# A change to a kernel

A Trainium2 kernel in Tile. Each change is traced through the code before it is run; then its result is given, and at the end why.

## The inputs

From the reference program:

~~~python
D_MODEL = 1024
BATCH = 1
SEQ = 2048
DEPTH = 1
GRID_W = 64
CTX_LEN = 256
D_MIX = D_MODEL
D_ATTN = D_MIX // 2
D_POOL = D_MIX - D_ATTN
MLA_HEADS = 4
QK_NOPE_DIM = 128
QK_ROPE_DIM = 64
QK_HEAD_DIM = QK_NOPE_DIM + QK_ROPE_DIM
V_HEAD_DIM = D_ATTN // MLA_HEADS
Q_LORA_RANK = 256
KV_LORA_RANK = 128
ROPE_AXIS_DIM = QK_ROPE_DIM // 2
ROPE_BASE = 10000.0
POOL_WINDOWS = (2, 4, 8, 16)
POOL_GROUPS = len(POOL_WINDOWS)
POOL_GROUP_DIM = D_POOL // POOL_GROUPS
Q_BLOCK = 128
NORM_EPS = 1e-6
OFF_CQ = 0
OFF_CKV = OFF_CQ + Q_LORA_RANK
OFF_KR = OFF_CKV + KV_LORA_RANK
OFF_GA = OFF_KR + QK_ROPE_DIM
OFF_PIN = OFF_GA + D_ATTN
OFF_GP = OFF_PIN + D_POOL
D_IN_PROJ = OFF_GP + D_POOL
kernel_name = "hymba_mla_pool_adaln_prefix"
_drawn_inputs = setup_inputs
def setup_inputs(seed: int = 0) -> dict:
    key = jax.random.key(seed)
    ks = jax.random.split(key, 20)
    f32 = jnp.float32
    nrm = lambda k, shape, s: jax.random.normal(k, shape, f32) * s
    return {
        "x": nrm(ks[0], (BATCH, SEQ, D_MODEL), 1.0),
        "c": nrm(ks[1], (BATCH, D_MODEL), 1.0),
        "ctx": nrm(ks[2], (BATCH, CTX_LEN, D_MODEL), 1.0),
        "c_ctx": nrm(ks[3], (D_MODEL,), 1.0),
        "w_mod": nrm(ks[4], (DEPTH, D_MODEL, 3 * D_MODEL), 0.5 * D_MODEL ** -0.5),
        "b_mod": nrm(ks[5], (DEPTH, 3 * D_MODEL), 0.02),
        "norm_g": 1.0 + nrm(ks[6], (DEPTH, D_MODEL), 0.1),
        "w_in": nrm(ks[7], (DEPTH, D_MODEL, D_IN_PROJ), D_MODEL ** -0.5),
        "q_lora_g": 1.0 + nrm(ks[8], (DEPTH, Q_LORA_RANK), 0.1),
        "w_uq": nrm(ks[9], (DEPTH, Q_LORA_RANK, MLA_HEADS * QK_HEAD_DIM), Q_LORA_RANK ** -0.5),
        "kv_lora_g": 1.0 + nrm(ks[10], (DEPTH, KV_LORA_RANK), 0.1),
        "w_ukv": nrm(ks[11], (DEPTH, KV_LORA_RANK, MLA_HEADS * (QK_NOPE_DIM + V_HEAD_DIM)), KV_LORA_RANK ** -0.5),
        "q_norm_g": 1.0 + nrm(ks[12], (DEPTH, QK_HEAD_DIM), 0.1),
        "k_norm_g": 1.0 + nrm(ks[13], (DEPTH, QK_HEAD_DIM), 0.1),
        "w_pool": nrm(ks[14], (DEPTH, POOL_GROUPS, POOL_GROUP_DIM, POOL_GROUP_DIM), POOL_GROUP_DIM ** -0.5),
        "pool_scale": 1.0 + nrm(ks[15], (DEPTH, D_POOL), 0.1),
        "w_out": nrm(ks[16], (DEPTH, D_MIX, D_MODEL), D_MIX ** -0.5),
    }
def setup_inputs(seed=0):
    import zlib
    import numpy as np
    out = dict(_drawn_inputs(seed))
    spreads = {}
    factors = {'ctx': 8.0,
     'c_ctx': 8.0,
     'b_mod': 5.518,
     'norm_g': 2.944,
     'q_lora_g': 8.0,
     'w_uq': 4.885,
     'kv_lora_g': 8.0,
     'q_norm_g': 8.0,
     'k_norm_g': 8.0,
     'pool_scale': 4.402}
    for name, (base, spread) in spreads.items():
        noise = np.random.default_rng([zlib.crc32(name.encode()), seed]).standard_normal(out[name].shape)
        drawn = base * np.exp(spread * noise) if base else spread * noise
        out[name] = __import__('jax').numpy.asarray(drawn.astype(out[name].dtype))
    for name, factor in factors.items():
        out[name] = (out[name] * factor).astype(out[name].dtype)
    return out
~~~

## The kernel

This version passes the check below. Parts that the changes do not touch are left out, as marked.

~~~python
from contextlib import ExitStack
import concourse.bass as bass
import concourse.tile as tile
from concourse import mybir
from concourse.masks import make_identity
from concourse._compat import with_exitstack
F32 = mybir.dt.float32
F32R = mybir.dt.float32r
F16 = mybir.dt.float16
AF = mybir.ActivationFunctionType
ALU = mybir.AluOpType
AX = mybir.AxisListType
S, L, D = 2048, 256, 1024
KT = D // 128
H = 4
DN, DR, DV = 128, 64, 128
DQK = DN + DR
QR = 256
NTOK = 448
HB = 256
NKEY = L + S
NJ = NKEY // 128
EPS = 1e-6
SCALE = DQK ** -0.5
KW = 1536
QKG, VG, PG = 2.0 ** 11, 2.0 ** 12, 15.0
LN2 = 0.6931471805599453
BUFS = {"W": 5, "B": 8, "M": 6, "T": 10, "U": 5}
STARTUP = "X0 N0 L0 K0 X1 A0 N1 B0 L1 C0 A1 D0 L2 E0 B1 K1 L3 G0 A2 E1 G1 C1 D1 B2 C2 A3 B3 E2 K2 F0 G2 R0 C3 K3 D2 E3 R1 R2 D3 G3 R3"
KPS = (8, 4, 0, 3)
LO_POOL = ((1, 0), (1, 1))
WLO_POOL = (0, 3)
TOK_ORDER = [(hf, k) for hf in (0, 1, "c", 2, 3, 4, 5, 6, 7) for k in range(2)]
TOK_STEPS = (0, 1, 5, 9, 14, 18, 27, 29, 30, 42, 48, 52, 55, 58, 63, 69, 72, 76)
AT = (0, 0, 2, 4, 6)
X_AT = {0: "c", 11: 2}
PROD_AT = {"c": (6, 2), 2: (16, 1), 4: (35, 3), 6: (54, 1)}
GATE_AT = (25, 3)
TW_AT = (3, 2)
KV_AT = 79
Q_AT = 87
ATT_AT = 88
ATT_N = 2
ATT_MAX = 18
LAG = 28
LAG_END, LAG_LAST = 28, 22
K_PF = (3, 5)
WO_AT = (1, 3, 5, 7, 11, 12, 13, 14)
BR_AT = 15
CHUNKS = ((0, 512), (512, 512), (1024, 512), (1536, 512), (2048, 256))
G_A, G_PIN, G_P = 448, 960, 1472
@with_exitstack
def tile_hybrid_block(ctx: ExitStack, tc: tile.TileContext, x, c, cx, c_ctx, w_mod, b_mod, norm_g,
                      w_in, q_lora_g, w_uq, kv_lora_g, w_ukv, q_norm_g, k_norm_g, w_pool,
                      pool_scale, w_out, rope_t, edge_t, out):
    nc = tc.nc
    x, cx, out = x[0], cx[0], out[0]
    w_mod, w_in, w_uq, w_ukv, w_pool, w_out = (w[0] for w in (w_mod, w_in, w_uq, w_ukv, w_pool, w_out))
    b_mod, norm_g, q_lora_g, kv_lora_g = b_mod[0], norm_g[0], q_lora_g[0], kv_lora_g[0]
    q_norm_g, k_norm_g, pool_scale, c = q_norm_g[0], k_norm_g[0], pool_scale[0], c[0]
    cst = ctx.enter_context(tc.tile_pool(name="cst", bufs=1))
    sb = ctx.enter_context(tc.tile_pool(name="sb", bufs=1))
    sm = ctx.enter_context(tc.tile_pool(name="sm", bufs=3))
    ps = ctx.enter_context(tc.tile_pool(name="ps", bufs=1, space=bass.MemoryType.PSUM))
    dr = ctx.enter_context(tc.tile_pool(name="dr", bufs=1, space=bass.MemoryType.DRAM))
    PBUFS = {"A": 5, "X": 2, "O": 1}
    uid = [0]
    def nm(s):
        uid[0] += 1
        return f"{s}{uid[0]}"
    def st(tag, shape, dt=F32):
        return sb.tile([128] + list(shape), dt, tag=tag, bufs=BUFS[tag], name=nm(tag))
    def pt(tag, shape=(512,), dt=F32):
        return ps.tile([128, *shape], dt, tag=tag, bufs=PBUFS[tag], name=nm("p" + tag))
    def small(n, tag):
        return sm.tile([128, n], F32, tag=tag, name=nm(tag))
    def split(src, hi, lo, eng=None):
        a = nc.scalar.activation(out=hi, in_=src, func=AF.Copy)
        (eng or nc.vector).tensor_tensor(out=lo, in0=src, in1=hi if hi.dtype == F16 else hi.bitcast(F32),
                                         op=ALU.subtract)
        return a.ins
    def rsqrt_mean(ssq, n, k, tag, gain=1.0):
        t = small(k, tag + "m")
        nc.vector.tensor_scalar(out=t, in0=ssq, scalar1=1.0 / (n * gain * gain), scalar2=EPS / (gain * gain),
                                op0=ALU.mult, op1=ALU.add)
        r = small(k, tag + "r")
        nc.gpsimd.tensor_tensor(out=r, in0=t, in1=nhalf[:, :k], op=ALU.pow)
        return r
    kd = dr.tile([H, 128, 3, NKEY], F16, name="kd")
    vd = dr.tile([128, NJ, 2, 128], F16, name="vd")
    qd = dr.tile([128, H * 4, 512, 2], F16, name="qd")
    qrd = dr.tile([128, 2 * 4, 512, 2], F16, name="qrd")
    gad = dr.tile([H, 128, S], F32, name="gad")
    brd = dr.tile([2, H, 128, S], F32, name="brd")
    gated = dr.tile([D], F32, name="gated")
    rvd = dr.tile([16, 512], F32, name="rvd")
    wd = dr.tile([12, 128, 2, KT, 128], F16, name="wd")
    ident = cst.tile([128, 128], F32, name="ident")
    make_identity(nc, ident)
    ident16 = cst.tile([128, 128], F16, name="ident16")
    nc.vector.tensor_copy(out=ident16, in_=ident)
    nhalf = cst.tile([128, 8], F32, name="nhalf")
    nc.vector.memset(nhalf, -0.5)
    junk = cst.tile([128, D], mybir.dt.bfloat16, name="junk")
    ones = cst.tile([128, 1], F32, name="ones")
    nc.vector.memset(ones, 1.0)
    ones2 = cst.tile([128, 128], F32, name="ones2")
    nc.vector.memset(ones2, 1.0)
    ssw = cst.tile([128, 20], F32, name="ssw")
    scl = cst.tile([128, 16], F32, name="scl")
    unscl = cst.tile([128, 14], F32, name="unscl")
    acs, shs = cst.tile([128, KT, 2], F32, name="acs"), cst.tile([128, KT, 2], F32, name="shs")
    queue = []
    def order(a, b, why):
        tc.add_manual_dep(b, a.name, mybir.DependencyInfo(mybir.DependencyClass.NoSync, mybir.DependencyReason.DATA),
                          reason=why)
    def load(out, in_):
        d = nc.sync.dma_start(out=out, in_=in_)
        if queue:
            if queue[-1] is not None:
                order(queue[-1], d.ins, "order of the first loads")
            queue.append(d.ins)
    queue.append(None)
    def to_cols(vecs, name):
        rows = st("T", [128])
        n = 0
        for v in vecs:
            k = v.shape[0] // 128
            load(out=rows[n:n + k, :], in_=v.rearrange("(a b) -> a b", b=128))
            n += k
        p = pt("X")
        nc.tensor.transpose(p[:, :n], rows[0:n, :], ident[0:n, 0:n])
        col = cst.tile([128, n], F32, name=name)
        nc.vector.tensor_copy(out=col, in_=p[:, :n])
        return col
    ccol = to_cols((c, c_ctx), "ccol")
    sc = cst.tile([128, 16], F32, name="sc")
    nc.scalar.activation(out=sc, in_=ccol, func=AF.Silu)
    half_src = {"c": (cx, 0)}
    for i in range(8):
        half_src[i] = (x, i * HB)
    xt = {}
    def load_x(hf):
        src, t0 = half_src[hf]
        t = st("B", [2, D])
        xt[hf] = t
        for k in range(2):
            load(out=t[:, k], in_=src[t0 + k * 128:t0 + (k + 1) * 128, :])
            ssq = small(1, "xs")
            nc.scalar.activation(out=junk, in_=t[:, k], func=AF.Square, accum_out=ssq)
            r = rsqrt_mean(ssq, D, 1, "x")
            nc.vector.tensor_scalar(out=t[:, k], in0=t[:, k], scalar1=r, scalar2=None, op0=ALU.mult)
    FORDER = [(f, g) for g in range(H) for f in (G_PIN, G_P, G_A)]
    wq = []
    def load_w(n):
        if n >= 24:
            w = st("B", [2, KT, 128], F16)
            nc.sync.dma_start(out=w, in_=wd[n % 12])
            wq.append(w)
            return
        f, g = FORDER[n % 12]
        raw = st("M", [KT, 128])
        load(out=raw, in_=w_in[:, f + g * 128:f + (g + 1) * 128].rearrange("(k p) n -> p k n", p=128))
        if n >= 12:
            w = st("B", [2, KT, 128], F16)
            split16(raw, w[:, 0], w[:, 1], scl[:, n - 12:n - 11])
            nc.sync.dma_start(out=wd[n - 12], in_=w)
        else:
            w = st("B", [2, KT, 128], F32R)
            split(raw, w[:, 0], w[:, 1])
            square(raw, n)
        wq.append(w)
    def scale_of(c, cols, bound=1.0):
        p = pt("X")
        nc.tensor.matmul(p[:, 0:cols.stop - cols.start], lhsT=ones2, rhs=ssw[:, cols], start=True, stop=True)
        t = small(1, "sca")
        nc.vector.reduce_sum(t, p[:, 0:cols.stop - cols.start], axis=AX.X)
        nc.vector.tensor_scalar(out=t, in0=t, scalar1=bound * 2.0 ** -30, scalar2=1e-30, op0=ALU.mult, op1=ALU.add)
        nc.gpsimd.tensor_tensor(out=scl[:, c:c + 1], in0=t, in1=nhalf[:, 0:1], op=ALU.pow)
    def unscale(c, a, b):
        nc.vector.tensor_tensor(out=unscl[:, c:c + 1], in0=scl[:, a:a + 1], in1=scl[:, b:b + 1], op=ALU.mult)
        nc.vector.reciprocal(out=unscl[:, c:c + 1], in_=unscl[:, c:c + 1])
    def split16(src, hi, lo, scale):
        nc.scalar.activation(out=hi, in_=src, func=AF.Copy, scale=scale)
        nc.vector.scalar_tensor_tensor(out=lo, in0=src, scalar=scale, in1=hi, op0=ALU.mult, op1=ALU.subtract)
    def square(src, c, scale=1.0):
        n = 1
        for k in src.shape[1:]:
            n *= k
        o = junk[:, 0:n]
        if len(src.shape) == 3:
            o = o.rearrange("p (a b) -> p a b", a=src.shape[1])
        nc.scalar.activation(out=o, in_=src, func=AF.Square, scale=scale, accum_out=ssw[:, c:c + 1])
    def feature_scales():
        p = pt("X")
        nc.tensor.matmul(p[:, 0:12], lhsT=ones2, rhs=ssw[:, 0:12], start=True, stop=True)
        t = cst.tile([128, 12], F32, name="fsc")
        nc.vector.tensor_scalar(out=t, in0=p[:, 0:12], scalar1=2.0 ** -30, scalar2=1e-30, op0=ALU.mult, op1=ALU.add)
        nc.gpsimd.tensor_tensor(out=scl[:, 0:12], in0=t, in1=nhalf[:, 0:1].broadcast_to([128, 12]), op=ALU.pow)
        nc.vector.tensor_scalar(out=unscl[:, 0:12], in0=scl[:, 0:12], scalar1=scl[:, 13:14], scalar2=None, op0=ALU.mult)
        nc.vector.reciprocal(out=unscl[:, 0:12], in_=unscl[:, 0:12])
    def mod_scale(si):
        for i, v in enumerate((ac, shc)):
            square(v[:, :, si], 16 + 2 * si + i, (32.0, 1.0)[i])
        scale_of(13 + si, slice(16 + 2 * si, 18 + 2 * si), 2.0)
        for o, v in ((acs, ac), (shs, shc)):
            nc.vector.tensor_scalar(out=o[:, :, si], in0=v[:, :, si], scalar1=scl[:, 13 + si:14 + si], scalar2=None,
                                    op0=ALU.mult)
    wt16 = []
# ... lines 210 to 229 left out
    def load_wtok(kk):
        raw = st("M", [2, NTOK])
        load(out=raw, in_=w_in[kk * 256:(kk + 1) * 256, 0:NTOK].rearrange("(k p) n -> p k n", p=128))
        k0 = kk % 2 * 2
        split(raw, wtok[0][kk // 2][:, k0:k0 + 2, :], wtok[1][kk // 2][:, k0:k0 + 2, :],
              nc.gpsimd if kk in WLO_POOL else None)
    scv = sc.rearrange("p (s k) -> p k s", k=KT)
    modc = cst.tile([128, 4, 4, 2], F32, name="modc")
    ac, shc = cst.tile([128, KT, 2], F32, name="ac"), cst.tile([128, KT, 2], F32, name="shc")
# ... lines 239 to 243 left out
    def produce(t, hf, k2):
# ... lines 245 to 248 left out
        for kk in range(2):
            for k in range(2):
                kt = k2 * 2 + kk
                nc.tensor.transpose(pv[:, kk, k * 128:(k + 1) * 128], t[:, k, kt * 128:(kt + 1) * 128], ident)
        h = st("T", [2, HB])
        for kk in range(2):
            kt = k2 * 2 + kk
            g_, s_ = (acs, shs) if hi.dtype == F16 else (ac, shc)
            nc.scalar.activation(out=h[:, kk, :], in_=pv[:, kk, :], func=AF.Identity,
                                 scale=g_[:, kt, si:si + 1], bias=s_[:, kt, si:si + 1])
        split(h, hi[:, k2 * 2:k2 * 2 + 2, :], lo[:, k2 * 2:k2 * 2 + 2, :], nc.gpsimd if (hf, k2) in LO_POOL else None)
    def tok_mm(p, hf, k, kts):
        hi, lo = hT[hf]
        c0 = QR if hf == "c" else 0
        for kt in kts:
            if hi.dtype == F16:
                wh, wl = (wt16[0][:, i, kt, c0:NTOK] for i in range(2))
            else:
                wh, wl = (w[kt // 4][:, kt % 4, c0:NTOK] for w in wtok)
            for n, (a, b) in enumerate(((hi, wh), (hi, wl), (lo, wh))):
                nc.tensor.matmul(p[:, c0:NTOK], lhsT=a[:, kt, k * 128:(k + 1) * 128], rhs=b,
                                 start=(kt == 0 and n == 0), stop=(kt == KT - 1 and n == 2))
    tokp = {}
    wms, accs = {}, {}
# ... lines 273 to 301 left out
    def mod_cols(b, s, mcv):
        sl = slice(2 * b, 2 * b + 2)
        nc.vector.tensor_tensor(out=modc[:, b, :, s], in0=mcv, in1=modc[:, b, :, s], op=ALU.add)
        nc.vector.scalar_tensor_tensor(out=ac[:, sl, s], in0=modc[:, b, 0:2, s], scalar=1.0, in1=normc[:, sl],
                                       op0=ALU.add, op1=ALU.mult)
        nc.vector.tensor_copy(out=shc[:, sl, s], in_=modc[:, b, 2:4, s])
    def mod_sum(b):
# ... lines 309 to 311 left out
        if k0:
            mp = pt("O")
            for k in range(k0):
                nc.tensor.matmul(mp[0:2, :], lhsT=scv[:, k, :], rhs=wm[k // 2][:, k % 2, :], start=(k == 0),
                                 stop=(k == k0 - 1))
            mrow = st("T", [512])
            nc.scalar.copy(out=mrow[0:2, :], in_=mp[0:2, :])
        for i in range(4):
            if k0:
                nc.tensor.matmul(mcv[:, i, :], lhsT=mrow[0:2, i * 128:(i + 1) * 128], rhs=ident[0:2, 0:2],
                                 start=True, stop=(k0 == KT))
            if k0 < KT:
                nc.tensor.matmul(mcv[:, i, 0:1], lhsT=accs[b][:, i * 128:(i + 1) * 128], rhs=ones,
                                 start=(k0 == 0), stop=True)
        for i, o in ((0, 8), (1, 0)):
# ... lines 327 to 335 left out
    def ctx_cols():
        for b in range(4):
            if KPS[b] < KT:
                mc = pt("X")
                for i in range(4):
                    nc.tensor.matmul(mc[:, i:i + 1], lhsT=accx[b // 2][:, b % 2, i * 128:(i + 1) * 128], rhs=ones,
                                     start=True, stop=True)
                mod_cols(b, 1, mc[:, 0:4])
            yield
    def vec_cols(n):
        nonlocal normc, bmc, qlc, kvlc, psc, qkc
        if n:
            col = to_cols((q_lora_g, kv_lora_g, q_norm_g[0:128], k_norm_g[0:128], pool_scale), "col2")
            qlc, kvlc, qkc, psc = col[:, 0:2], col[:, 2:3], col[:, 3:5], col[:, 5:9]
        else:
            col = to_cols((norm_g, b_mod[0:2 * D]), "col")
            normc, bmc = col[:, 0:8], col[:, 8:24]
    def first_tok(b, hf):
        for k in range(2):
            if b == 0:
                tokp[hf, k] = pt("A")
            tok_mm(tokp[hf, k], hf, k, (2 * b, 2 * b + 1))
# ... lines 358 to 382 left out
    act = {"L": mod_load, "X": load_x, "N": vec_cols, "K": load_wtok, "F": load_w, "R": load_rest,
           "A": lambda b: KPS[b] < KT and mod_sums(b), "B": mod_sum,
           "C": lambda b: produce(xt[0], 0, b), "E": lambda b: produce(xt[1], 1, b),
           "D": lambda b: first_tok(b, 0), "G": lambda b: first_tok(b, 1)}
# ... lines 387 to 390 left out
    edge = cst.tile([128, 4, 16], F32, name="edge")
    nc.sync.dma_start(out=edge, in_=edge_t.partition_broadcast(128))
    gr = cst.tile([128, 2, 2, DR], F32, name="gr")
# ... lines 394 to 406 left out
    gmx = cst.tile([128, 2, 4], F32, name="gmx")
    nc.vector.tensor_reduce(out=gmx, in_=gpm.rearrange("p s (a b) -> p s a b", a=4), op=ALU.max, axis=AX.X)
    gm = cst.tile([128, 8], F32, name="gm")
# ... lines 410 to 420 left out
    gqk = cst.tile([128, 1], F32, name="gqk")
# ... lines 422 to 424 left out
    def prod(hf):
        if hf not in xt:
            load_x(hf)
        t = xt.pop(hf)
        hw = st("B", [2, KT, HB], F16)
        hT[hf] = (hw[:, 0], hw[:, 1])
        for k2 in range(KT // 2):
            produce(t, hf, k2)
            yield
    def tok(hf, k):
        is_c = hf == "c"
        c0 = QR if is_c else 0
        j = k if is_c else 2 + hf * 2 + k
        n16 = j - 2
# ... lines 439 to 444 left out
        if hT[hf][0].dtype == F16:
            nc.scalar.activation(out=u[:, c0:NTOK], in_=p[:, c0:NTOK], func=AF.Copy,
                                 scale=unscl[:, 12 + is_c:13 + is_c])
        else:
            nc.scalar.copy(out=u[:, c0:NTOK], in_=p[:, c0:NTOK])
        yield
        if not is_c:
            cs = st("U", [2, DR])
            nc.sync.dma_start(out=cs, in_=rope_t[hf * 2 + k])
# ... lines 454 to 457 left out
        for i, (a, b) in enumerate(((0, 256), (256, 384), (384, 448))):
            if i or not is_c:
                nc.scalar.activation(out=junk[:, a:b], in_=u[:, a:b], func=AF.Square, accum_out=ssq[:, i:i + 1])
        rkv = rsqrt_mean(ssq[:, 1:2], 128, 1, "kv")
        nc.vector.tensor_scalar(out=u[:, 256:384], in0=u[:, 256:384], scalar1=rkv, scalar2=None, op0=ALU.mult)
        kr = sm.tile([128, DR], F32, tag="krp", bufs=2, name=nm("kr"))
        if is_c:
            nc.gpsimd.tensor_tensor(out=kr, in0=u[:, 384:448], in1=kg, op=ALU.mult)
        else:
            rq = rsqrt_mean(ssq[:, 0:1], QR, 1, "cq")
            nc.vector.tensor_scalar(out=u[:, 0:256], in0=u[:, 0:256], scalar1=rq, scalar2=None, op0=ALU.mult)
            kr2 = sm.tile([128, DR], F32, tag="krq", bufs=2, name=nm("kr2"))
# ... lines 470 to 476 left out
        yield
        first = 2 if is_c else 0
        tp = pt("X")
        for i in range(first, 3):
            nc.tensor.transpose(tp[:, i * 128:(i + 1) * 128], u[:, i * 128:(i + 1) * 128], ident)
        lh, ll = st("T", [3, 128], F32R), st("T", [3, 128], F32R)
        tv = tp[:, 0:384].rearrange("p (i n) -> p i n", i=3)
        split(tv[:, first:], lh[:, first:], ll[:, first:])
        yield
        vp = st("T", [2, 128], F16)
# ... lines 487 to 491 left out
        for n, (a, w) in enumerate(((lh, 0), (lh, 1), (ll, 0))):
            nc.tensor.matmul(kp, lhsT=a[:, 2, :], rhs=uk[w], start=(n == 0), stop=(n == 2))
        k4 = kp.rearrange("p (h n) -> p h n", h=H)
        sk = small(H, "sk")
# ... lines 496 to 506 left out
        ksl = slice(j * 128, (j + 1) * 128)
        if not is_c:
            qs = st("M", [H, DQK])
            qsf = qs.rearrange("p h n -> p (h n)")
            sqq = small(H, "sq")
            for b in range(2):
                qp = pt("A")
                n = 0
                for i in range(2):
                    for a, w in ((lh, 0), (lh, 1), (ll, 0)):
                        nc.tensor.matmul(qp[:, 0:384], lhsT=a[:, i, :], rhs=uq[w][:, i, b * 384:(b + 1) * 384],
                                         start=(n == 0), stop=(n == 5))
                        n += 1
# ... lines 520 to 537 left out
        for h in range(H):
            nc.tensor.transpose(tp[:, h * 128:(h + 1) * 128], kn[:, h, :], ident)
        kh, kl = st("T", [H, 128], F16), st("T", [H, 128], F16)
        khf, klf = kh.rearrange("p h n -> p (h n)"), kl.rearrange("p h n -> p (h n)")
# ... lines 542 to 546 left out
        for h in range(H):
            nc.tensor.transpose(tk[:, h], krp[:, h].rearrange("p c d -> p (c d)"), ident16)
        rk3 = st("U", [H, 128], F16)
        nc.vector.tensor_copy(out=rk3, in_=tk)
# ... lines 551 to 554 left out
        for h in range(H):
            nc.tensor.transpose(tp[:, h * 128:(h + 1) * 128], qs[:, h, 0:DN], ident)
        qo = st("T", [512, 2], F16)
        split(tp, qo[:, :, 0], qo[:, :, 1])
# ... lines 559 to 561 left out
        for i in range(2):
            nc.tensor.transpose(tp[:, i * 128:(i + 1) * 128],
                                m1[:, 2 * i:2 * i + 2, :].rearrange("p h n -> p (h n)"), ident)
        qro = st("U", [256, 2], F16)
# ... lines 566 to 568 left out
    pinc = cst.tile([128, H, 16], F32, name="pinc")
    nc.vector.memset(pinc, 0.0)
    gpc = cst.tile([128, H, 8], F32, name="gpc")
    nc.vector.memset(gpc, 0.0)
    def feat_mm(n, halves, got):
# ... lines 574 to 579 left out
        for i, hf in enumerate(halves):
            hi, lo = hT[hf]
            m = 0
            for kt in range(KT):
                for a, b in ((0, hi), (0, lo), (1, hi)):
                    nc.tensor.matmul(p[:, i * HB:(i + 1) * HB], lhsT=w[:, a, kt, :], rhs=b[:, kt, :],
                                     start=(m == 0), stop=(m == 23))
                    m += 1
# ... lines 588 to 590 left out
    def feat(b):
# ... lines 592 to 597 left out
        for g in range(H):
# ... lines 599 to 632 left out
            nc.scalar.activation(out=gp[:, 8:520], in_=got.pop(), func=AF.Silu, scale=un[1])
            if not last:
                nc.gpsimd.tensor_copy(out=gpc[:, g, :], in_=gp[:, 512:520])
            yield
# ... lines 637 to 641 left out
            while n0 < e:
                n1 = e if e - n0 <= 512 else n0 + 260
                pp = pt("O")
                for n, (w, r) in enumerate(((wph, ph), (wph, pl), (wpl, ph))):
                    nc.tensor.matmul(pp[:, 0:n1 - n0], lhsT=w[:, g, :], rhs=r[:, n0:n1],
                                     start=(n == 0), stop=(n == 2))
                bo = st("T", [512])
# ... lines 649 to 653 left out
    def gate_row():
# ... lines 655 to 668 left out
        for n in range(2):
            p = pt("X")
            nc.tensor.matmul(p[0:1, :], lhsT=ones, rhs=acc[:, n * 512:(n + 1) * 512], start=True, stop=True)
            nc.vector.tensor_tensor(out=g[0:1, n * 512:(n + 1) * 512], in0=p[0:1, :],
                                    in1=bm[0:1, n * 512:(n + 1) * 512], op=ALU.add)
        nc.sync.dma_start(out=gated.unsqueeze(0), in_=g[0:1, :])
    def iter_call(f, *a):
        f(*a)
        yield
    def run(*gens):
        for g in gens:
            for _ in g:
                pass
# ... lines 682 to 703 left out
    K, V, qop = {}, [], {}
    def load_k(h, tiles=(0, 1)):
        for i in tiles:
            n = min(KW, NKEY - i * KW)
            t = st("B", [3, n], F16)
            nc.sync.dma_start(out=t, in_=kd[h, :, :, i * KW:i * KW + n])
            K.setdefault(h, []).append(t)
    wuv = []
    def load_v():
        t = st("B", [NJ, 2, 128], F16)
        nc.sync.dma_start(out=t, in_=vd)
        V.append(t)
        raw, w = st("T", [512]), st("M", [2, 512], F32R)
        nc.sync.dma_start(out=raw.rearrange("p (h n) -> p h n", h=H),
                          in_=w_ukv.rearrange("p (h t n) -> p t h n", h=H, t=2)[:, 1])
        nc.vector.tensor_scalar(out=raw, in0=raw, scalar1=kvlc, scalar2=1.0 / VG, op0=ALU.mult, op1=ALU.mult)
        split(raw, w[:, 0], w[:, 1])
        wuv.append(w)
    def load_q(blk):
        h, qb = blk
        t = st("M", [2, 512, 2], F16)
        r0 = (h % 2) * 64
        nc.sync.dma_start(out=t[:, 0], in_=qd[:, h * 4 + qb])
        for r in (0, 64):
            nc.sync.dma_start(out=t[r:r + 64, 1], in_=qrd[r0:r0 + 64, h // 2 * 4 + qb])
        qop[blk] = t.rearrange("p a (s i x) c -> p a c s i x", s=2, i=2)
    tbuf, pbuf = [], []
    blocks = [(h, qb) for h in range(H) for qb in range(4)]
    NP = 2 * len(blocks)
    TP, RS = {}, {}
    def flat(t):
        return t.rearrange("p a b c d -> p (a b c d)")
    def ksegs(c0, w):
        segs = []
        while w:
            i, o = divmod(c0, KW)
            n = min(w, KW - o)
            segs.append((i, o, n))
            c0, w = c0 + n, w - n
        return segs
    def scores(p, i):
        blk = blocks[p // 2]
        kt, q = K[blk[0]], qop[blk]
        if i == 0:
            if p < 2:
# ... lines 749 to 751 left out
        sp = []
        for n, (c0, w) in enumerate(CHUNKS):
            b = pt("A" if n < 4 else "X")
            s0 = 0
            for ki, o, sn in ksegs(c0, w):
                for m, (a, c, kc) in enumerate(((0, 0, 0), (0, 0, 1), (0, 1, 0), (1, 0, 2), (1, 1, 2))):
                    nc.tensor.matmul(b[:, s0:s0 + sn], lhsT=q[:, a, c, p % 2, i], rhs=kt[ki][:, kc, o:o + sn],
                                     start=(m == 0), stop=(m == 4))
                s0 += sn
# ... lines 761 to 768 left out
        if p == NP - 1:
            for n, (c0, w) in enumerate(CHUNKS):
                nc.scalar.activation(out=flat(TP[p])[:, i * NKEY + c0:i * NKEY + c0 + w], in_=sp[n][:, :w], func=AF.Exp,
                                     bias=ng, scale=escale, accum_out=rs[:, n:n + 1])
            RS.setdefault(p // 2, []).append(rs)
            yield
            return
        for n, (c0, w) in enumerate(CHUNKS):
            e = st("T", [512])
            nc.scalar.activation(out=e[:, :w], in_=sp[n][:, :w], func=AF.Exp, bias=ng, scale=escale,
                                 accum_out=rs[:, n:n + 1])
            j0, j1 = c0 // 128, (c0 + w) // 128
            nc.vector.transpose(TP[p][:, :, i, j0:j1, :].rearrange("p q j b -> p j q b"),
                                e[:, :w].rearrange("p (j q b) -> p j q b", q=4, b=32))
        RS.setdefault(p // 2, []).append(rs)
        yield
    PT, pool_last, pv_done = {}, [], []
    def shuffle(p):
        src = TP.pop(p)
        if p < 3:
            pbuf.append(st("W", [4, 2, NJ, 32]))
        dst = pbuf[p % 3]
        for iq in range(4):
            for jq in range(4):
                last = nc.sync.dma_start(out=dst[32 * jq:32 * jq + 32, iq], in_=src[32 * iq:32 * iq + 32, jq])
        PT[p] = dst
        return last.ins
    O = {}
    def pv_mm(p, o, j2, t):
        for jj in range(2):
            j = 2 * j2 + jj
            for m, (a, c) in enumerate(((0, 0), (1, 0), (0, 1))):
                i = nc.tensor.matmul(o, lhsT=V[0][:, j, a], rhs=t[:, c, jj], start=(j == 0 and m == 0),
                                     stop=(j == NJ - 1 and m == 2))
        pv_done.append(i.ins)
    def out_bank(p):
        if p // 2 not in O:
            O[p // 2] = pt("OX"[p // 2 % 2])
        return O[p // 2][:, (p % 2) * 256:(p % 2) * 256 + 256]
    def pv_last(p):
        o = out_bank(p)
        e = flat(TP.pop(p))
        for j2 in range(NJ // 2):
            b = pt("A")
            bv = b.rearrange("p (j q i b) -> p j q i b", j=2, q=4, i=2)
            for jj in range(2):
                for i in range(2):
                    j0 = i * NKEY + (2 * j2 + jj) * 128
                    nc.tensor.transpose(bv[:, jj, :, i, :], e[:, j0:j0 + 128], ident)
            t = st("M", [2, 2, 8, 32], F16)
            tail.append(split(b.rearrange("p (j x b) -> p j x b", j=2, x=8), t[:, 0], t[:, 1]))
            pv_mm(p, o, j2, t)
            yield
    def pv(p):
# ... lines 823 to 825 left out
        def halves(j2):
            t = st("M", [2, 2, 8, 32], F16)
            s2 = src[:, :, 2 * j2:2 * j2 + 2, :].rearrange("p x j b -> p j x b")
            a = nc.scalar.activation(out=t[:, 0], in_=s2, func=AF.Copy)
            if p == NP - 2:
                tail.append(a.ins)
            eng = nc.vector if j2 == 4 or (p == NP - 2 and j2 % 2) else nc.gpsimd
            lo = eng.tensor_tensor(out=t[:, 1], in0=s2, in1=t[:, 0], op=ALU.subtract)
            if eng is nc.gpsimd:
                pool_last.append(lo.ins)
            ts.append(t)
        for j2 in range(NJ // 2):
            if j2 == 0:
                halves(0)
                halves(1)
            if j2 + 2 < NJ // 2:
                halves(j2 + 2)
            t = ts.pop(0)
            pv_mm(p, o, j2, t)
            yield
    def norm(n):
        h, qb = blocks[n]
        s4 = small(4, "s4")
        for i in range(4):
            nc.vector.reduce_sum(s4[:, i:i + 1], RS[n][i], axis=AX.X)
        nc.vector.reciprocal(out=s4, in_=s4)
        b = pt("XO"[n % 2])
        nc.tensor.transpose(b[0:4, 0:128], s4, ident)
        rr = sm.tile([4, 128], F32, tag="rr", bufs=2, name=nm("rr"))
        nc.vector.tensor_copy(out=rr, in_=b[0:4, 0:128])
        nc.sync.dma_start(out=rvd[n].rearrange("(s n i r) -> s i n r", s=2, n=4, i=2)[0],
                          in_=rr[0:2].rearrange("i (n r) -> i n r", n=4))
        nc.sync.dma_start(out=rvd[n].rearrange("(s n i r) -> s i n r", s=2, n=4, i=2)[1],
                          in_=rr[2:4].rearrange("i (n r) -> i n r", n=4))
        rb = st("T", [512])
        nc.sync.dma_start(out=rb, in_=rvd[n].partition_broadcast(128))
        ga = st("T", [512])
        nc.sync.dma_start(out=ga, in_=gad[h, :, qb * 512:(qb + 1) * 512])
        return ga, rb
    def gate_norm(ga, rb):
        m = nc.gpsimd.tensor_tensor(out=ga.rearrange("p (r n) -> p r n", n=16),
                                    in0=ga.rearrange("p (r n) -> p r n", n=16),
                                    in1=rb.rearrange("p (n r) -> p r n", n=16), op=ALU.mult)
        order(pool_last[-1], m.ins, "the halves come first")
        return ga
    def latents(n):
        o = O.pop(n)
        ol = [st("T", [512], F32R) for _ in range(2)]
        split(o, *ol)
        return ol, o
    def finish(n, ol, gau):
        h, qb = blocks[n]
        ol, b = ol
        for m, (a, c) in enumerate(((0, 0), (1, 0), (0, 1))):
            i = nc.tensor.matmul(b, lhsT=wuv[0][:, a, h * 128:(h + 1) * 128], rhs=ol[c], start=(m == 0), stop=(m == 2))
            order(pv_done[-1], i.ins, "products of the next block come first")
        br = st("T", [512])
        nc.vector.tensor_tensor(out=br.rearrange("p (r n) -> p r n", n=16),
                                in0=b.rearrange("p (n r) -> p r n", n=16),
                                in1=gau.rearrange("p (r n) -> p r n", n=16), op=ALU.mult)
        nc.sync.dma_start(out=brd[0, h, :, qb * 512:(qb + 1) * 512], in_=br)
    wo, wraw, tail, sums_made = {}, {}, [], []
    def load_wo(a, b):
        raw = st("B", [4, 512])
        nc.sync.dma_start(out=raw, in_=w_out[a * 512:(a + 1) * 512, b * 512:(b + 1) * 512]
                          .rearrange("(k p) n -> p k n", p=128))
        wraw[a, b] = raw
    def wo_pair(key, raw, tag, engs=(None, None)):
        if tag == "W":
            w = st("W", [2, 4, 512], F32R)
            wo[key] = (w[:, 0], w[:, 1])
        else:
            wo[key] = (st("B", [4, 512], F32R), st("B", [4, 512], F32R))
        hi, lo = wo[key]
        for k, eng in zip((0, 2), engs):
            a = nc.scalar.activation(out=hi[:, k:k + 2], in_=raw[:, k:k + 2], func=AF.Copy)
            order(tail[-1], a.ins, "the last block of attention comes first")
            (eng or nc.vector).tensor_tensor(out=lo[:, k:k + 2], in0=raw[:, k:k + 2], in1=hi[:, k:k + 2].bitcast(F32),
                                    op=ALU.subtract)
            yield
    def out_weights():
        for a, b in ((0, 0), (0, 1), (1, 0), (1, 1)):
            yield from wo_pair(f"B{a}{b}", wraw[a, b], "W", (nc.gpsimd, nc.gpsimd) if a == 0 else (None, None))
    def wo_sums():
        def wo_sum(out, a, b, op):
            for k in (0, 2):
                i = nc.vector.tensor_tensor(out=out[:, k:k + 2], in0=a[:, k:k + 2], in1=b[:, k:k + 2], op=op)
                order(op_last[3], i.ins, "the first operands come first")
                sums_made.append(i.ins)
        b00, b01, b10, b11 = (wraw.pop((a, b)) for a in range(2) for b in range(2))
        t1, t2 = st("B", [4, 512]), st("B", [4, 512])
        wo_sum(t1, b01, b00, ALU.subtract)
        wo_sum(b01, b11, b01, ALU.subtract)
        yield
        wo_sum(t2, b01, b00, ALU.add)
        yield from wo_pair("T2", t2, "W")
        wo_sum(t2, b10, t2, ALU.subtract)
        yield from wo_pair("T1", t1, "B")
        yield from wo_pair("T3", b01, "B")
        yield from wo_pair("T4", t2, "W")
    def pv_all():
        ol = None
        for p in range(NP - 2):
            if p % 2:
                gr_ = norm(p // 2)
            for k, _ in enumerate(pv(p)):
                if k == 3 and ol:
                    finish(p // 2 - 1, ol, gate_norm(*gaus))
                    ol = None
                yield
            if p % 2:
                ol, gaus = latents(p // 2), gr_
        for k, _ in enumerate(pv_last(NP - 1)):
            if k == 3:
                finish(NP // 2 - 2, ol, gate_norm(*gaus))
                gr_ = norm(NP // 2 - 1)
            yield
        yield from pv(NP - 2)
        finish(NP // 2 - 1, latents(NP // 2 - 1), gate_norm(*gr_))
    PER = 10
    WO_PF = {26: (0, 0), 27: (0, 1), 28: (1, 0), 29: (1, 1)}
    pg = pv_all()
    def attn():
        done = 0
        for p in range(NP):
            if p % 2 == 0 and p // 2 + 1 < len(blocks):
                load_q(blocks[p // 2 + 1])
            gc = p * PER
            h = p // 8 + 1
            for i in range(2):
                for _ in scores(p, i):
                    gc += 1
                    lag = LAG - max(0, min(LAG - LAG_LAST, (gc - LAG_END * PER) / 4))
                    while done < (gc - lag) * 9 / PER:
                        next(pg)
                        done += 1
                    yield
            if p == NP - 1:
                return
            with tc.issue_after(shuffle(p)):
                if h < H and p % 8 in K_PF:
                    load_k(h, (K_PF.index(p % 8),))
                if p in WO_PF:
                    load_wo(*WO_PF[p])
                if p == 30:
                    pairs.append(load_pair(0))
    FORM = ((1, "A00", "B00"), (6, "S2", "T2"), (5, "S1", "T1"), (7, "S3", "T3"), (2, "A01", "B10"),
            (3, "S4", "B11"), (4, "A11", "T4"))
    pairs, op_last = [], []
    def load_pair(t2):
        br, xr = st("B", [8, HB]), st("B", [2, 2, 512])
        nc.sync.dma_start(out=br, in_=brd[:, :, :, t2 * HB:(t2 + 1) * HB].rearrange("a h p n -> p (a h) n"))
        nc.sync.dma_start(out=xr.rearrange("p k n c -> p k (n c)"),
                          in_=x[t2 * HB:(t2 + 1) * HB, :].rearrange("(k p) n -> p k n", p=128))
        return br, xr
    def close(t2, xr, k, n, o, c0=0, c1=512, ops=(ALU.mult, ALU.add)):
        last = t2 == 7 and (k, n) == (1, 0)
        eng = nc.vector if last else nc.gpsimd
        for a, op in zip((g[n], xr[:, k, n]), (ALU.mult, ALU.add)):
            if op in ops:
                eng.tensor_tensor(out=o[:, c0:c1] if op == ALU.mult else xr[:, k, n, c0:c1], in0=o[:, c0:c1],
                                  in1=a[:, c0:c1], op=op)
        r0 = t2 * HB + k * 128
        nc.sync.dma_start(out=out[r0:r0 + 128, n * 512 + c0:n * 512 + c1], in_=xr[:, k, n, c0:c1])
    def products(b, c, w, first, last_, c0=0, c1=512, kts=range(4)):
        for kt in kts:
            for m, (x0, x1) in enumerate(((0, 0), (0, 1), (1, 0))):
                nc.tensor.matmul(b[:, c0:c1], lhsT=c[:, x0, kt, :], rhs=w[x1][:, kt, c0:c1],
                                 start=(first and kt == kts[0] and m == 0), stop=(last_ and kt == kts[-1] and m == 2))
    def operand(src):
        c = st("M", [2, 4, 128], F32R)
        a = nc.scalar.activation(out=c[:, 0], in_=src, func=AF.Copy)
        if sums_made:
            order(sums_made[5], a.ins, "the first sums of the weights come first")
        op_last.append(nc.vector.tensor_tensor(out=c[:, 1], in0=src, in1=c[:, 0].bitcast(F32), op=ALU.subtract).ins)
        return c
    def blocks_of(br):
        return {f"A{m}{k}": br[:, 4 * k:4 * k + 4, m * 128:(m + 1) * 128] for m in range(2) for k in range(2)}
    def plain_pair(t2, br, xr):
        v = blocks_of(br)
        c = {key: operand(v[key]) for key in ("A00", "A10", "A01", "A11")}
        bank = {}
        yield
        for a in range(2):
            for n in range(2):
                for m in range(2):
                    if a == 0:
                        bank[m, n] = pt("A")
                    products(bank[m, n], c[f"A{m}{a}"], wo[f"B{a}{n}"], a == 0, a == 1)
                    yield
                    if a:
                        o = st("T", [512])
                        nc.vector.tensor_tensor(out=o, in0=bank[m, n], in1=g[n], op=ALU.mult)
                        close(t2, xr, m, n, o, ops=(ALU.add,))
    def sums_of(br):
        v = blocks_of(br)
        for key, a, b, op in (("S1", "A10", "A11", ALU.add), ("S2", "S1", "A00", ALU.subtract),
                              ("S3", "A00", "A10", ALU.subtract), ("S4", "A01", "S2", ALU.subtract)):
            v[key] = v["A10"] if key == "S3" else st("T", [4, 128])
            nc.vector.tensor_tensor(out=v[key], in0=v[a], in1=v[b], op=op)
        return v
    def out_pair(t2, v, xr, early={}):
        def add(b, a, c0=0, c1=512):
            o = st("T", [512])
            nc.vector.tensor_tensor(out=o[:, c0:c1], in0=b[:, c0:c1], in1=a[:, c0:c1], op=ALU.add)
            return o
        for i, a, b in (FORM if t2 > 1 else [FORM[j] for j in (0, 4, 5, 1, 2, 3, 6)]):
            c = early.pop(a, None) or operand(v[a])
            pb = pt("A")
            cols = ((0, 256), (256, 512)) if t2 == 7 and i == 4 else ((0, 512),)
            for c0, c1 in cols:
                products(pb, c, wo[b], True, True, c0, c1)
            if i == 1:
                p1 = st("T", [512])
                nc.scalar.copy(out=p1, in_=pb)
            elif i == 6:
                u = add(pb, p1)
            elif i == 5:
                z = add(pb, u)
                if t2 == 1:
                    close(t2, xr, 0, 1, add(p3, z))
            elif i == 7:
                close(t2, xr, 1, 1, add(pb, z))
                y = add(pb, u)
            elif i == 2:
                close(t2, xr, 0, 0, add(pb, p1))
            elif i == 3:
                p3 = pb
                if t2 > 1:
                    close(t2, xr, 0, 1, add(pb, z))
            else:
                for c0, c1 in cols:
                    close(t2, xr, 1, 0, add(pb, y, c0, c1), c0, c1)
            yield
    queue.clear()
    load_w(1)
    at = attn()
    step = 0
    for b in range(4):
        if b:
            run(prod(2 * b + 1))
            if b < 3:
                load_x(2 * b + 2)
        for _ in feat(b):
            for g in plan.pop(step, ()):
                next(g, None)
            if step in X_AT:
                load_x(X_AT[step])
            if step == KV_AT:
                load_k(0, (0,))
            if step == Q_AT:
                load_k(0, (1,))
                load_q(blocks[0])
                load_v()
            if step >= ATT_AT:
                for _ in range(min(ATT_N, ATT_MAX - (step - ATT_AT) * ATT_N)):
                    next(at)
            step += 1
    for _ in at:
        pass
    ow = out_weights()
    gb = st("M", [D])
    nc.sync.dma_start(out=gb, in_=gated.partition_broadcast(128))
    g = [gb[:, 0:512], gb[:, 512:1024]]
    for n, _ in enumerate(pg):
        for _ in range(WO_AT.count(n)):
            next(ow)
        if n == BR_AT:
            first = plain_pair(0, *pairs.pop())
            next(first)
    for _ in ow:
        pass
    sums = wo_sums()
    early = {}
    for n, _ in enumerate(first):
        if n == 0:
            br, xr = load_pair(1)
        if n < 3:
            next(sums, None)
        elif n == 3:
            early["A00"], early["A01"] = (operand(blocks_of(br)[key]) for key in ("A00", "A01"))
            v = sums_of(br)
        elif n == 5:
            early["S4"] = operand(v["S4"])
        else:
            next(sums, None)
    for _ in sums:
        pass
    for t2 in range(1, 8):
        nxt = None
        for n, _ in enumerate(out_pair(t2, v, xr, early)):
            if n == 1 and t2 < 7:
                br, nxr = load_pair(t2 + 1)
            if n == 3 and t2 < 7:
                nv = sums_of(br)
        if t2 < 7:
            v, xr = nv, nxr
_INS = ['x', 'c', 'ctx', 'c_ctx', 'w_mod', 'b_mod', 'norm_g', 'w_in', 'q_lora_g', 'w_uq', 'kv_lora_g',
        'w_ukv', 'q_norm_g', 'k_norm_g', 'w_pool', 'pool_scale', 'w_out']
_TABS = ('rope_t', 'edge_t')
def _shape_tables():
    import numpy as np
    row = np.repeat(np.arange(S // 64, dtype=np.float32), 64)
    colp = np.tile(np.arange(64, dtype=np.float32), S // 64)
    inv = np.float32(10000.0) ** (-np.arange(16, dtype=np.float32) / np.float32(16))
    ar, ak = row[:, None] * inv, colp[:, None] * inv
    ang = np.concatenate([ar, ar, ak, ak], axis=-1).astype(np.float32)
    cos, sin = np.cos(ang).astype(np.float32), np.sin(ang).astype(np.float32)
    sin[:, 0:16] *= -1
    sin[:, 32:48] *= -1
    rope = np.stack([cos, sin], axis=1).reshape(16, 128, 2, DR)
    edge = np.ones((4, 16), np.float32)
    t = np.concatenate([np.arange(8), np.arange(S - 8, S)])
    for g in range(4):
        w = 2 ** (g + 1)
        cnt = np.clip(t - w // 2 + w, 0, S) - np.clip(t - w // 2, 0, S)
        edge[g] = (np.float32(w) / cnt.astype(np.float32)).astype(np.float32)
    return [np.ascontiguousarray(a) for a in (rope, edge.reshape(64))]
def kernel(**inputs):
    import numpy as _np
    import concourse.bacc as _bacc
    import concourse.tile as _tile
    from concourse import mybir as _mybir
    from concourse.bass_utils import run_bass_kernel_spmd as _run
    nc = _bacc.Bacc("TRN2", target_bir_lowering=False, num_devices=1, dynamic_dma_scratch_size=1024)
    arrays, args = {}, []
    vals = [(n, _np.ascontiguousarray(inputs[n])) for n in _INS]
    vals += list(zip(_TABS, _shape_tables()))
    for name, a in vals:
        arrays[f"in_{name}_dram"] = a
        args.append(nc.dram_tensor(f"in_{name}_dram", a.shape, _mybir.dt.from_np(a.dtype), kind="ExternalInput").ap())
    args.append(nc.dram_tensor("out_0_dram", (1, S, D), F32, kind="ExternalOutput").ap())
    with _tile.TileContext(nc, schedule_with_timeline_sim=True) as tc:
        tile_hybrid_block(tc, *args)
    r = _run(nc, [arrays], core_ids=[0])
    return r.results[0]["out_0_dram"]
~~~

## The check

Each version is built for the chip and then run in the instruction-level simulator with its race detector on. The run must end, and the outputs must be finite and agree with the reference within bounds. A version can fail by a data race, a semaphore race, a deadlock, NaN or inf, wrong values, a read of memory that it has not written, or a refusal by the build. The simulator fills memory that was never written with NaN and refuses most reads of bytes that still belong to an earlier tile. Tile gives a tile its slot at its first write; tiles of one tag take their slots in the order in which the code first writes them, while other ready work may be reordered; a deadlock over slots is found when the kernel is built.

## Change 1, to the kernel above

~~~diff
--- before.py
+++ after.py
@@ -45,8 +45,8 @@
 LAG = 28
 LAG_END, LAG_LAST = 28, 22
 K_PF = (3, 5)
-WO_AT = (1, 3, 5, 7, 11, 12, 13, 14)
-BR_AT = 15
+WO_AT = (1, 4, 7, 10, 13, 14, 15, 16)
+BR_AT = 17
 CHUNKS = ((0, 512), (512, 512), (1024, 512), (1536, 512), (2048, 256))
 G_A, G_PIN, G_P = 448, 960, 1472
 @with_exitstack
@@ -990,8 +990,11 @@
     def products(b, c, w, first, last_, c0=0, c1=512, kts=range(4)):
         for kt in kts:
             for m, (x0, x1) in enumerate(((0, 0), (0, 1), (1, 0))):
-                nc.tensor.matmul(b[:, c0:c1], lhsT=c[:, x0, kt, :], rhs=w[x1][:, kt, c0:c1],
-                                 start=(first and kt == kts[0] and m == 0), stop=(last_ and kt == kts[-1] and m == 2))
+                i = nc.tensor.matmul(b[:, c0:c1], lhsT=c[:, x0, kt, :], rhs=w[x1][:, kt, c0:c1],
+                                     start=(first and kt == kts[0] and m == 0),
+                                     stop=(last_ and kt == kts[-1] and m == 2))
+                if not sums_made:
+                    order(pv_done[-1], i.ins, "products with V come first, as they hold a buffer")
     def operand(src):
         c = st("M", [2, 4, 128], F32R)
         a = nc.scalar.activation(out=c[:, 0], in_=src, func=AF.Copy)
~~~

### Trace

1. Hunks in order.
 - `WO_AT` and `BR_AT`: the points of the remaining `pg` loop at which `next(ow)` and the first `next(first)` run. This moves tag W tiles (weights B00 to B11) and tag M tiles (four operands) in code order.
 - `products`: the matmul is kept as `i`. While `sums_made` is empty, an edge puts it after `pv_done[-1]`. Operands, banks and start/stop flags keep their values.

2. Is n = 17 reached? `pv_all` yields 30·9 + 9 + 9 = 288 times. Part of `scores` is left out; `PER = 10` says ten yields per p, so gc ends at 320. The lag is then 28 − 6 = 22, and `done` stops at the first integer not below 298·0.9 = 268.2, which is 269. That leaves 19 yields, n = 0 to 18. Here n = 0 ends pv(29), n = 1 to 9 are `pv_last`, and n = 10 to 18 are pv(30) with j2 = n − 10. So 17 is reached and `first` is bound.

3. Generator counts: `out_weights` yields 4·2 = 8 times and `WO_AT` has eight entries, the last at 16. `for _ in ow` runs the rest out. At n = 1, `tail[-1]` exists, since `pv_last` appended its first split before that yield.

4. W slots: five. The printed part shows three `pbuf` tiles; `tbuf` is filled in left-out lines, and two fit the count. For B00, B01 and B10, pbuf[1] (last used by p = 28), pbuf[2] (p = 29) and the p = 30 score buffer, after its shuffle, come free. For B11 the p = 31 buffer frees after the `pv_last` transposes, all written by n = 9. B11 is coded at n = 15 and 16. Its ACT follows `tail[-1]`, which at n = 16 is the copy of halves(8). Does halves(8) wait for B11? It needs an M slot and pbuf[0], not a new W tile. No ring.

5. M slots: six. `gb` holds one to the end and `wuv` one until the last `finish`. Four serve the halves and then the four operands. In pv(30), halves(j2 + 2) is coded at step j2:
 - n = 10 codes halves 0, 1 and 2;
 - n = 13 (j2 = 3) codes halves(5);
 - n = 16 (j2 = 6) codes halves(8), the last.

 At the old value 15, halves(8) would be first written after the operands, so it could need a slot that only plain products free. At 17 every halves tile precedes A00, A10, A01 and A11.

6. Does the new edge close a cycle? The last instruction in `pv_done` is from `pv_mm` with j2 = 8. It needs halves(8), whose slot comes from an earlier `pv_mm`. None of these waits on an operand. Then operands take slots as halves 5 to 8 are consumed, and the products follow. Chain: halves(8), `pv_mm` 8, A00·B00. With n = 15 the ring could have closed through the M slot; at 17 it runs one way.

7. Which products get the edge? `next(first)` at n = 17 stops at the yield after the operands. Resumed after `pg` ends, it traces the 12 matmuls for a = 0, n = 0, m = 0. At n == 0 of that loop `next(sums)` runs and `sums_made` gains 4 entries. The condition is false afterwards, so only those 12 carry the edge. The remaining products do not carry it themselves. Is that harmful? They write their own A banks (four banks of five) and read operands and weights whose writers Tile tracks. The gap does not affect data.

8. Edge type: `order` is NoSync, so it must join instructions of one engine. Both ends are TensorE matmuls; the Trainium skill's PSUM page states that matmuls start and complete in program order. The data dependencies carry their own semaphores.

9. Accumulation flags: `start` is true at kt == 0 and m == 0 for a = 0, and `stop` at the last matmul of a = 1, as before the edit. Groups in different tag A tiles sit in different banks. The last pv sums go to the X bank for block 15, distinct from A.

10. Later orderings: `wo_sum` uses `op_last[3]`, available once four operands are traced at n = 17. `sums_made[5]` is read by the operands coded at n == 3 of `first`; nexts at 0 and 1 add 4 and 2 entries, so index 5 exists. A11's operand must get its slot first: with `gb` and `wuv` held, four slots remain for four operands after the halves go. That fits exactly.

11. Are `finish` and `latents` of block 15 hit? They take T tiles and reuse their own bank; the T tiles of plain_pair are coded after them, as its products follow `pg`. B tag order is unmoved, since `load_pair(0)` is issued at p == 30 and out_weights writes only W.

12. Forecast: no fault follows from the printed lines. The riskiest point is the M slot under the new edge, closed by `halves(j2 + 2)` being exhausted at j2 = 6, before `BR_AT = 17`. Remaining risk lies in the left-out yields of `scores`.

Verdict before the run: it passes the check (chance of passing: 92 in 100).

### Result

The version passed the check. It also gave the right result on a Trainium2 chip.

## Why change 1 passed

A near version deadlocked:

~~~text
DeadlockException: Deadlock detected!
Tile M2483_13874 (needed by I-13875, InstActivation from kernel.py::829) is waiting for a slot of tag 'M' of pool 'sb' (bufs=6); all of that tag's slots are held by M1158_6442, M2439_13620, M2479_13862, M2480_13865, M2481_13868, M2482_13871.
Tile B2490_13923 (needed by I-13925, InstTensorTensor from kernel.py::912) is waiting for a slot of tag 'B' of pool 'sb' (bufs=8); all of that tag's slots are held by B1156_6439, B2238_12475, B2280_12707, B2324_12959, B2367_13202, B2408_13430, B2488_13919, B2489_13920.
If the tiles on a line above must be live at the same time, raise bufs= for their tag or give some of them another tag.
[cut]
~~~

From that version to this one:

~~~diff
--- before.py
+++ after.py
@@ -46,6 +46,6 @@
 LAG_END, LAG_LAST = 28, 22
 K_PF = (3, 5)
-WO_AT = (1, 3, 5, 7, 11, 12, 13, 14)
-BR_AT = 15
+WO_AT = (1, 4, 7, 10, 13, 14, 15, 16)
+BR_AT = 17
 CHUNKS = ((0, 512), (512, 512), (1024, 512), (1536, 512), (2048, 256))
 G_A, G_PIN, G_P = 448, 960, 1472
~~~

The place most easily broken is tag `M`, with six slots. `gb` and `wuv`'s tile hold two of them, and `operand` takes one each for A00, A10, A01 and A11. That leaves nothing for a `halves` tile first written after the four operands while a plain product still has to free one.

The new edge, `order(pv_done[-1], i.ins, ...)`, makes the first twelve plain products wait for the last PV product. That product needs the tile of `halves(8)`, written in code at n = 16, where j2 = 6 runs `halves(j2 + 2)`. `BR_AT = 17` runs `next(first)` after it, so the last `halves` tile comes ahead of the operands. PV then drains, the operands take the freed slots, and the products follow.

The near version kept `BR_AT = 15`, where the code had come only as far as `halves(7)`. Its message fits: `M2483_13874`, needed by an InstActivation, finds all six slots held, by `wuv`'s tile, `gb` and the four operands `M2479_13862` to `M2482_13871`. The waiting tile is that of `halves(8)`: line 829 is the copy in `halves`, and `nm` numbers the tile right after the operands. PV waits for that tile, the products wait for PV, and the operands' tiles keep their slots until the products have read them. The `B` line is likely a consequence, since `wo_sum` needs slots held by pending work. The rule on first-write order within a tag comes from the check's description, the holders from the message.

The trace in hindsight. The deciding work is in steps 5 and 6: `halves(8)` is coded at n = 16, so at 17 it precedes the four operands, and the chain runs one way.

Step 5's "so it could need a slot that only plain products free" at the old value is right, but is no deadlock alone: in the passing kernel with `BR_AT = 15` the products had no edge to PV and could free the slot. Step 6 supplies the edge.

False: step 8's "so it must join instructions of one engine". In the version that passed, `order(sums_made[5], a.ins, ...)` joins a sum on `nc.vector` to a copy on `nc.scalar`. That both ends of the new edge are TensorE matmuls is true.

The loop count of 19 yields in step 2 rests on left-out yields of `scores`; step 4's two `tbuf` tiles are a guess. The pass is consistent with both. The doubt whether 17 is reached is settled, as `first` must be bound.

To carry over. When an added ordering edge makes consumers of one set of tiles wait for an instruction that needs another tile of the same tag, check that this other tile is first written earlier in the code than the held set, counting the slots that stay occupied throughout.
